# A change to a kernel

A Trainium2 kernel in raw Bass. Each change is traced through the code before it is run; then its result is given, and at the end why.

## The inputs

From the reference program:

~~~python
D_MODEL = 1024
BATCH = 1
SEQ = 256
DEPTH = 2
CTX_LEN = 256
GRID_W = 64
HALF_W = D_MODEL // 2
OUT_W = 2 * HALF_W
NA_HEADS = 8
NA_HD = HALF_W // NA_HEADS
NA_WIN_ROWS = 8
NA_WIN_COLS = 16
DN_HEADS = 4
DN_DK = HALF_W // DN_HEADS
DN_DV = DN_DK
WA_HEADS = 8
WA_KV_HEADS = 2
WA_GROUP = WA_HEADS // WA_KV_HEADS
WA_HD = HALF_W // WA_HEADS
WINDOW = 128
SSD_HEADS = 8
SSD_HD = HALF_W // SSD_HEADS
SSD_INNER = SSD_HEADS * SSD_HD
SSD_GROUPS = 2
SSD_STATE = 128
CHUNK = 64
CONV_K = 5
ROPE_BASE = 10000.0
EPS = 1e-6
NEG_INF = -1e30
FF_DENSE = 2816
N_EXPERTS = 8
TOP_K = 2
FF_EXPERT = 3584
N_EVEN = (DEPTH + 1) // 2
N_ODD = DEPTH // 2
EV_SIZES = (NA_HEADS * NA_HD, NA_HEADS * NA_HD, NA_HEADS * NA_HD, DN_HEADS * DN_DK, DN_HEADS * DN_DK, DN_HEADS * DN_DV, DN_HEADS * DN_DV, 4 * DN_HEADS)
EV_IN = sum(EV_SIZES)
OD_IN = sum(OD_SIZES)
kernel_name = 'hybrid_natten_deltanet_swa_ssd_moe_dit'
F32 = jnp.float32
~~~

The reference program's inputs, by name, type and shape:

~~~text
x: float32 [1, 256, 1024]
c: float32 [1, 1024]
ctx: float32 [1, 256, 1024]
c_ctx: float32 [1024]
ada_w: float32 [2, 1024, 6144]
ada_b: float32 [2, 6144]
norm_w: float32 [2, 4, 1024]
ev_w_in: float32 [1, 1024, 3600]
ev_w_out: float32 [1, 1024, 1024]
na_rpb: float32 [1, 8, 15, 31]
dn_conv: float32 [1, 5, 1536]
dn_a_log: float32 [1, 2, 4]
dn_dt_bias: float32 [1, 2, 4]
dn_norm: float32 [1, 128]
ffn_w1: float32 [1, 1024, 2816]
ffn_w3: float32 [1, 1024, 2816]
ffn_w2: float32 [1, 2816, 1024]
od_w_in: float32 [1, 1024, 2320]
od_w_out: float32 [1, 1024, 1024]
wa_sink: float32 [1, 8]
ssd_conv: float32 [1, 5, 1024]
ssd_a_log: float32 [1, 2, 8]
ssd_dt_bias: float32 [1, 2, 8]
ssd_d: float32 [1, 8]
ssd_norm: float32 [1, 512]
moe_router: float32 [1, 1024, 8]
moe_w1: float32 [1, 8, 1024, 3584]
moe_w3: float32 [1, 8, 1024, 3584]
moe_w2: float32 [1, 8, 3584, 1024]
~~~

## The kernel

This version passes the check below. Parts that the changes do not touch are left out, as marked.

~~~python
from contextlib import ExitStack
import concourse.bass as bass
from concourse import mybir
F32 = mybir.dt.float32
F32R = mybir.dt.float32r
U32 = mybir.dt.uint32
ALU = mybir.AluOpType
ACT = mybir.ActivationFunctionType
AX = mybir.AxisListType
P = 128
D = 1024
KD = D // P
LAT, CTX = 256, 256
T = 4
# ... lines 15 to 18 left out
E, FE = 8, 3584
EPS = 1e-6
TAPS = 5
# ... lines 22 to 30 left out
def build(nc, t, out):
    with ExitStack() as ctx:
# ... lines 33 to 35 left out
        def sb_split(name, width, shape=None, parts=None):
            at = (nc.sbuf_base + 31) // 32 * 32
# ... lines 38 to 42 left out
        def rounded(v):
            width, parts = twins[v.tensor.name]
            for a, b, twin in parts:
                if a <= v.offset < b:
                    return bass.AP(tensor=twin, offset=v.offset - a, ap=[[b - a, v.ap[0][1]]] + [list(x) for x in v.ap][1:])
        stage_sems = []
        def sem(name):
            s = nc.alloc_semaphore(name=name)
            stage_sems.append(s)
            return s
        bank = [ctx.enter_context(nc.psum_tensor(f"bank{i}", [P, 512], F32)) for i in range(8)]
        def quad(i):
            return bank[i][:, :].rearrange("p (a b) -> p a b", a=4)
        X = sb_split("residual", T * D, [P, T, D])
# ... lines 57 to 85 left out
            def link(ins):
                chain[key][1] += 1
                ins.then_inc(chain[key][0], 1)
                eng.wait_ge(chain[key][0], chain[key][1])
            return link
        def high(act, hi, v):
            return act.activation(rounded(hi), v, ACT.Copy)
        def low(dve, v, hi):
            return dve.tensor_tensor(rounded(v), v, rounded(hi).bitcast(F32), ALU.subtract)
# ... lines 95 to 235 left out
        def attention(tag, pairs, qT, kT_of, v_of, bias_of, sink_of, prob, probT, pool_beside, act_beside, act_after, dve_beside, bias_ready=None, pe_beside=None, sp_beside=None):
# ... lines 237 to 247 left out
            with nc.Block() as block:
# ... lines 249 to 256 left out
                def _(pe):
                    def scores(i):
                        tile, c = pairs[i]
                        lo = lo_of(i)
# ... lines 261 to 273 left out
                    def turn(i):
                        for part in range(2):
                            pe.wait_ge(s_n, 2 * i + part + 1)
                            if i:
                                pe.wait_ge(s_tc, 2 * (i - 1) + part + 1)
                            for b in range(lo_of(i) // P, 4):
                                mm = pe.transpose(bank[4 + part][:, b * P:b * P + P], prob[:, i % 2, part, b * P:b * P + P], ident)
                            mm.then_inc(s_t, 1)
# ... lines 282 to 335 left out
                def _(act):
                    def expo(i, part):
                        lo, bias = lo_of(i), column(nm, i, part)
# ... lines 339 to 345 left out
                    def copy_t(i, part):
                        lo = lo_of(i)
# ... lines 348 to 386 left out
        with nc.Block() as block:
# ... lines 388 to 453 left out
            def _(pe):
# ... lines 455 to 467 left out
                def turn(k):
                    for i in range(4):
                        if k == 0:
                            pe.wait_ge(s_xa, i // 2 + 1) if i % 2 == 0 else pe.wait_ge(s_xv, 1 + (i + 1) // 2)
                        mm = pe.transpose(bank[k][:, i * P:(i + 1) * P], xn0[:, i, k * P:(k + 1) * P], ident)
                    mm.then_inc(s_tp, 1)
# ... lines 474 to 608 left out
            def _(dve):
                def split(p):
# ... lines 611 to 614 left out
                    elif p == WCH:
                        for g in range(2):
                            hi = wgh[:, :, 32 * g:32 * g + 8]
# ... lines 618 to 750 left out
        def columns_and_turns(tag, n_raw, raw, cols_out, n_g, gs, gc, ngc, gl, ekd, exps, after, turned):
# ... lines 752 to 755 left out
            with nc.Block() as block:
                @block.tensor
                def _(pe):
# ... lines 759 to 762 left out
                    def turn(j):
                        if j >= 4:
                            pe.wait_ge((s_kva, s_kvv)[j % 2], (j - 4) // 2 + 1)
                        for b, src in enumerate(turned[j][0]):
                            mm = pe.transpose(bank[4 + j % 4][:, b * P:b * P + P], src, ident)
                        mm.then_inc(s_kv, 1)
# ... lines 769 to 814 left out
        with nc.Block() as block:
# ... lines 816 to 819 left out
            def _(pe):
# ... lines 821 to 824 left out
                def turn(j):
                    if j >= 4:
                        pe.wait_ge((s_kva, s_kvv)[j % 2], (j - 4) // 2 + 1)
                    for b, src in enumerate(dn_turned[j][0]):
                        mm = pe.transpose(bank[4 + j % 4][:, b * P:b * P + P], src, ident)
                    mm.then_inc(s_kv, 1)
# ... lines 831 to 911 left out
        with nc.Block() as block:
# ... lines 913 to 916 left out
            def _(pe):
# ... lines 918 to 945 left out
                def first(j):
# ... lines 947 to 1112 left out
        S, VN = cut(12288, 2, 512), cut(13312, 2, 512)
# ... lines 1114 to 1127 left out
        def token_tail(tag, l, which, gate_lat, gate_ctx, base, s_y):
            s_ss, s_r, s_stt, s_xa, s_sx, s_rx, s_xna, s_xnv, s_tp, s_ma, s_mv, s_hi, s_lo = (sem(f"{tag}_{x}") for x in
# ... lines 1130 to 1192 left out
            def turn(pe, i):
                pe.wait_ge(s_xna, i + 1)
                pe.wait_ge(s_xnv, i + 1)
                for k in range(KD):
                    pe.transpose(quad(2 * i + k // 4)[:, k % 4, :], xn[:, i % 2, k * P:k * P + P], ident).then_inc(s_tp, 1)
# ... lines 1198 to 1211 left out
        s_h1, s_h3, s_sl, s_g, s_13h, s_13l = (sem(f"ffn_{x}") for x in ("h1", "h3", "silu", "gated", "w13_high", "w13_low"))
        s_dn, s_dy, s_dh, s_dl = (sem(f"ffn_{x}") for x in ("down", "down_y", "down_high", "down_low"))
# ... lines 1214 to 1445 left out
        FS = cut(7232, 8, NTOK)
# ... lines 1447 to 1467 left out
        CONV_POOL, CONV_DVE = (0, 2, 4), (1, 3, 5, 6, 7)
# ... lines 1469 to 1476 left out
        with nc.Block() as block:
# ... lines 1478 to 1534 left out
            def _(pe):
# ... lines 1536 to 1542 left out
                def up(n, m, tok):
                    for k in range(KD):
                        w = (W13H[n % NS][:, m, k, :], W13[n % NS][:, m, k, :])
                        mm = split_matmul(pe, bank[4 * m + n % 2][:, tok], w, (hT[:, k, tok], catT[:, k, tok]), k == 0, k == KD - 1)
                    return mm
                def down(c, f, i, half):
                    x, o = tile_of[i], halves[half]
                    return split_matmul(pe, bank[2 * i + half][:, :], (gh(c)[:, f, x], GT[c][:, f, x]), (W2H[c % NS][:, f, o], W2[c % NS][:, f, o]),
                                        c == 0 and f == 0, c == NC - 1 and f == 1)
# ... lines 1552 to 1747 left out
            def _(dve):
# ... lines 1749 to 1757 left out
                def split_od(p):
                    if p < OCH:
                        dve.wait_ge(s_odh, p + 1)
                        n = slice(0, od_cols(p))
                        low(dve, WI[p % NOD][:, :, n], WIH[p % NOD][:, :, n]).then_inc(s_odl, 1)
# ... lines 1763 to 1775 left out
                for n in range(NF):
                    split_13(n + 2)
                    dve.wait_ge(s_sl, n + 1)
# ... lines 1779 to 1807 left out
                def rope(c):
                    src = rope_src(c)
# ... lines 1810 to 1813 left out
                    dve.tensor_tensor(src, rt[:, 0, :], rt[:, 1, :], ALU.add).then_inc(s_rd, 1)
                    dve.wait_ge(s_rd, c + 1)
                def convolve_channels(channels):
                    dve.wait_ge(s_csp, 1)
                    for c in channels:
                        dve.wait_ge(*od_copies(9 + c))
                        a, at_ = conv_halves(FS[:, c, :]), TAPS * CONV_DVE.index(c)
                        for k in range(TAPS):
                            if k == 0:
                                dve.tensor_scalar(a, CS[:, c, :, 0:256], SSDCONV(0, c), None, ALU.mult).then_inc(s_cd, 1)
                            else:
                                dve.wait_ge(s_cd, at_ + k)
# ... lines 1826 to 1874 left out
        s_h0, s_xs, s_st, s_hd, s_h, s_ld, s_lx, s_cb, s_mt, s_mu, s_yd, s_yo, s_yv, s_xd = (sem(f"ssd_{x}") for x in
# ... lines 1876 to 1884 left out
        def w1_high(act, k):
            act.wait_ge(s_wo1[k], 16)
            high(act, WO1H[k], WO1[k]).then_inc(s_w1h, 1)
        def w1_low(dve, k):
            dve.wait_ge(s_w1h, k + 1)
            low(dve, WO1[k], WO1H[k]).then_inc(s_w1l, 1)
        def cat1_low(dve, part):
            ks = slice(4 * part, 4 * part + 4)
            dve.wait_ge(s_c1h, part + 1)
            low(dve, catT[:, ks, lat1], hT[:, ks, lat1]).then_inc(s_c1l, 1)
        def ssd_pool(pool):
            pool.memset(H, 0.0).then_inc(s_h0, 1)
            pool.wait_ge(s_h0, 1)
            for n, (i, d, tile) in enumerate(ssd_steps):
                if n < 6:
                    if n >= 2:
                        pool.wait_ge(s_st, n - 1)
                    pool.tensor_tensor(heads(XS[:, n % 2, :], 8), heads(XT1[:, tile, :], 8), spread(hcol(DTD, tile, d), 8, HD), ALU.mult).then_inc(s_xs, 1)
# ... lines 1903 to 1907 left out
        def ssd_pe(pe):
            for n, (i, d, tile) in enumerate(ssd_steps):
# ... lines 1910 to 1938 left out
                if n < 6:
                    pe.wait_ge(s_xs, n + 1)
# ... lines 1941 to 1945 left out
        def ssd_act(act):
            high(act, hT[:, 0:4, lat1], catT[:, 0:4, lat1]).then_inc(s_c1h, 1)
# ... lines 1948 to 2013 left out
        def norm_act(act):
# ... lines 2015 to 2029 left out
            high(act, hT[:, 4:8, lat1], catT[:, 4:8, lat1]).then_inc(s_c1h, 1)
# ... lines 2031 to 2041 left out
        def out1_front(pe, i):
# ... lines 2043 to 2045 left out
            for k in range(4):
                pe.wait_ge(s_w1l, k + 1)
                for half in range(2):
                    o = slice(512 * half, 512 * half + 512)
                    split_matmul(pe, bank[2 * i + half][:, :], (hT[:, k, x], catT[:, k, x]), (WO1H[k][:, o], WO1[k][:, o]), k == 0, False)
        xn1, tmp1, ysq1 = cut(0, 2, D), cut(2048, D), cut(3072, 2, 512)
        wr = cut(28672, KD, E)
# ... lines 2053 to 2057 left out
        ixf, ee, tot = sm[:, 128:144], sm[:, 144:160], sm[:, 160:176]
        base, placed, rowf = sm[:, 176:192], sm[:, 192:224], sm[:, 224:228]
        most = sb("most_tokens", [1, 1], mybir.dt.int32)
# ... lines 2061 to 2068 stand in the diff
        rows_in = catT[:, 0:2, :].rearrange("p a b -> p (a b)")
        silu_h, prod, prodTh, prodTl = hT[:, 0:2, :], hT[:, 2:4, :], hT[:, 4:6, :], catT[:, 5:7, :]
# ... lines 2071 to 2077 left out
        early = [X[:, 2, :], X[:, 3, :], xn1[:, 0, :], xn1[:, 1, :]]
# ... lines 2079 to 2081 left out
        s_out = sem("result_stored")
        def at(e, times, add):
# ... lines 2084 to 2091 stand in the diff
            for e in range(E):
                body(e)
        def is_first(e):
            return e == 0
        def is_last(e):
            return e == E - 1
        def turns_before(e, add=0):
# ... lines 2099 to 2136 stand in the diff
            def turn_bank_free(pe, e, i):
                if not (is_first(e) and i < 0):
                    pe.wait_ge(s_mf, turns_before(e, i - 1))
                return turn_bank(e, i)
            def gather(pe, e, i, g):
                b = turn_bank_free(pe, e, i)
                for k in range(4):
                    kk = 4 * g + k
                    mm = pe.transpose(quad(b)[:, k, :], rows_in[:, kk * P:kk * P + P], ident)
                mm.then_inc(s_ms, 1)
            def gathered_high(act, e, i, g, q, modulated):
                act.wait_ge(s_ms, turns_before(e, i + 1))
                for k in range(4):
                    kk = 4 * g + k
                    ins = act.activation(xl[q][:, kk, :], quad(turn_bank(e, i))[:, k, :], ACT.Identity,
                                         bias=shift1[:, kk:kk + 1], scale=scale1[:, kk:kk + 1])
                ins.then_inc(s_vx, 1)
                act.wait_ge(s_vx, modulated + 1)
                act.activation(rounded(xh[q][:, 4 * g:4 * g + 4, :]), xl[q][:, 4 * g:4 * g + 4, :], ACT.Copy).then_inc(s_mh, 1)
            def gathered_low(dve, e, i, g, q):
                dve.wait_ge(s_mh, turns_before(e, i + 1))
                v = slice(4 * g, 4 * g + 4)
                low(dve, xl[q][:, v, :], xh[q][:, v, :]).then_inc(s_mf, 1)
            if r == 0:
# ... lines 2161 to 2169 left out
                halves = [slice(0, 512), slice(512, 1024)]
                tile_of = [slice(0, P), slice(P, 2 * P)]
                def front_sp(sp):
# ... lines 2173 to 2182 stand in the diff
                    out1_front(pe, 1)
                    norm_pe(pe)
                    pe.wait_ge(s_c1l, 2)
                    for i in range(2):
                        for half, o in enumerate(halves):
# ... lines 2188 to 2209 left out
                    pe.matmul(bank[1][:, 0:8], cst("before"), sel[:, 0:8], start=True, stop=True)
                    pe.matmul(bank[1][:, 8:16], cst("before"), sel[:, 8:16], start=True, stop=False)
# ... lines 2212 to 2215 left out
                    for g in range(2):
                        for k in range(4):
                            for i in range(2):
                                mm = pe.matmul(quad(turn_bank(0, g - 2))[:, k, :], xn1[:, i, (4 * g + k) * P:(4 * g + k + 1) * P], disp0[:, i, :], start=(i == 0), stop=(i == 1))
                        mm.then_inc(s_ms, 1)
# ... lines 2221 to 2227 stand in the diff
                        for half in range(2):
                            act.wait_ge(s_y, 2 * i + half + 1)
                            act.activation(ysq1[:, half, :], bank[2 * i + half][:, :], ACT.Square, accum_out=ss[:, 2 * i + half:2 * i + half + 1]).then_inc(s_ss, 1)
                    def normed(i):
                        for half, h in enumerate(halves):
                            act.wait_ge(s_xa, 2 * i + half + 1)
                            act.activation(G[:, i, h], X[:, i, h], ACT.Square, accum_out=ssx[:, 2 * i + half:2 * i + half + 1]).then_inc(s_sx, 1)
                        act.wait_ge(s_rx, i + 1)
                        act.activation(xn1[:, i, halves[0]], X[:, i, halves[0]], ACT.Copy, scale=rx[:, i:i + 1]).then_inc(s_xna, 1)
# ... lines 2237 to 2243 left out
                    squares(1)
# ... lines 2245 to 2251 stand in the diff
                        gathered_high(act, 0, g - 2, g, 0, g)
                def front_dve(dve):
# ... lines 2254 to 2260 stand in the diff
                            dve.wait_ge(s_xa, 2 * i)
                        for half, h in enumerate(halves):
                            dve.scalar_tensor_tensor(tmp1[:, h], bank[2 * i + half][:, :], rr[:, i:i + 1], G[:, 2, h], ALU.mult, ALU.mult).then_inc(s_stt, 1)
                        for half, h in enumerate(halves):
                            dve.wait_ge(s_stt, 2 * i + half + 1)
                            dve.tensor_tensor(X[:, i, h], X[:, i, h], tmp1[:, h], ALU.add).then_inc(s_xa, 1)
                        dve.wait_ge(s_rx, i + 1)
                        dve.tensor_scalar(xn1[:, i, halves[1]], X[:, i, halves[1]], rx[:, i:i + 1], None, ALU.mult).then_inc(s_xnv, 1)
                    def pick(i):
                        a, io = slice(8 * i, 8 * i + 8), cst("iota")[:, 0:8]
# ... lines 2271 to 2292 left out
                    link(dve.tensor_copy(pos, bank[1][:, 0:16]))
# ... lines 2294 to 2300 stand in the diff
                    link(dve.tensor_tensor(pos, pos, base, ALU.add))
                    every = lambda v, j: v.rearrange("p (i a e) -> p i a e", i=2, a=j)
                    link(dve.tensor_tensor(every(placed, 2), every(oh, 2), every(pos, 1).to_broadcast([P, 2, 2, 8]), ALU.mult))
                    link(dve.tensor_reduce(rowf, placed.rearrange("p (a e) -> p a e", e=8), AX.X, ALU.add))
                    dve.tensor_copy(row_of[:, :], rowf).then_inc(s_ix, 1)
                    link(dve.tensor_reduce(tot[:, 0:1], bank[1][:, 16:24], AX.X, ALU.max))
                    dve.tensor_copy(most[:, :], tot[0:1, 0:1])
                    dve.wait_ge(s_e1, 1)
                    link(dve.tensor_scalar(ee[:, 2:4], ee[:, 0:2], 1.0, None, ALU.add))
                    link(dve.reciprocal(ee[:, 4:6], ee[:, 2:4]))
# ... lines 2311 to 2360 left out
                out_bank = [[bank[1], bank[2]], [bank[3], bank[4]]]
                def last_pe_front(pe):
# ... lines 2363 to 2367 left out
                    for half, h in enumerate(halves):
                        pe.matmul(out_bank[0][half][:, :], ident, early[0][:, h], start=True, stop=False)
                def last_pe(pe):
                    pe.wait_ge(s_md, 1)
                    for i in range(2):
                        for half, h in enumerate(halves):
                            if i == 0:
# ... lines 2375 to 2381 stand in the diff
                        for half, h in enumerate(halves):
                            if i == 0:
                                act.wait_ge(s_d7, half + 1)
                                v = out_bank[0][half][:, :]
# ... lines 2386 to 2388 left out
                            act.activation(silu_h[:, half, :], v, ACT.Square, accum_out=fse[:, 2 * i + half:2 * i + half + 1]).then_inc(s_sq7, 1)
                            if half == 0 or i == 0:
                                act.wait_ge(s_sq7, 2 * i + half + 1)
                def last_pool(pool):
                    link = linker(pool, "pool")
                    for i in range(2):
                        pool.wait_ge(s_sq7, 2 * i + 2)
                        link(pool.tensor_tensor(rre[:, i:i + 1], fse[:, 2 * i:2 * i + 1], fse[:, 2 * i + 1:2 * i + 2], ALU.add))
# ... lines 2397 to 2403 stand in the diff
                        dve.wait_ge(s_sq7, half + 1)
                        dve.tensor_tensor(early[1][:, h], out_bank[0][half][:, :], G[:, 3, h], ALU.mult).then_inc(s_tg, 1)
                    dve.wait_ge(s_ea, 2)
                    for half, h in enumerate(halves):
                        dve.wait_ge(s_d7, half + 3)
                        dve.tensor_tensor(early[2][:, h], out_bank[1][half][:, :], early[2][:, h], ALU.add).then_inc(s_sum, 1)
                    for i in range(2):
                        if i == 1:
                            for half, h in enumerate(halves):
# ... lines 2413 to 2415 left out
                        for half, h in enumerate(halves):
                            dve.wait_ge(s_tg, 2 * i + half + 1)
                            dve.scalar_tensor_tensor(result[i][:, h], early[2 * i + 1][:, h], rre[:, i:i + 1], X[:, i, h], ALU.mult, ALU.add).then_inc(s_res, 1)
                def last_sp(sp):
                    for i in range(2):
                        for half, h in enumerate(halves):
                            sp.wait_ge(s_res, 2 * i + half + 1)
# ... lines 2423 to 2442 stand in the diff
                    fetch_rows(pool, 0)
                    pool.wait_ge(s_ms, 2)
            with nc.Block() as block:
# ... lines 2446 to 2480 stand in the diff
                        for j in range(4):
                            mm = pe.transpose(quad(b)[:, j, :], prod[:, (parity(e) + n) % 2, j * P:j * P + P], ident)
                        mm.then_inc(s_ms, 1)
                    def down(e, i, n):
                        c = n % NB
                        if c == 0 and not is_first(e):
# ... lines 2487 to 2495 stand in the diff
                                hi = rounded(prodTh[:, (parity(e) + n) % 2, x])
                                lo = rounded(prodTl[:, (parity(e) + n) % 2, x])
                                st, sp_ = c == 0 and jj == 0, c == NB - 1 and jj == 3
                                for half in range(2):
                                    o = slice(half * 512, half * 512 + 512)
# ... lines 2501 to 2530 stand in the diff
                    if r == 0:
                        last_pe_front(pe)
                    down(E - 1, NB, NB - 1)
# ... lines 2534 to 2536 left out
                def _(act):
# ... lines 2538 to 2578 stand in the diff
                        last_act(act)
                    else:
                        copy_y(E)
                @block.gpsimd
                def _(pool):
# ... lines 2584 to 2586 left out
                    if r == 0:
# ... lines 2588 to 2594 stand in the diff
                            pool.wait_ge(s_y7v, 1)
# ... lines 2596 to 2599 left out
                        if r == 0 and is_last(e):
# ... lines 2601 to 2603 left out
                        if r == 0 and e == E - 2:
                            early_rows(pool)
                @block.vector
                def _(dve):
                    def turned_low(e, i, n):
                        dve.wait_ge(s_mh, turns_before(e, i + 1))
# ... lines 2610 to 2641 stand in the diff
        full = nc.values_load(most[0:1, 0:1], engines=mybir.ALL_ENGINES, min_val=0, max_val=LAT)
        with nc.If(full > P):
# ... lines 2644 to 2647 left out
            with nc.Block() as block:
# ... lines 2649 to 2666 left out
                def _(dve):
# ... lines 2668 to 2671 left out
                    for i in range(2):
                        dve.wait_ge(s_fr, i + 1)
                        link(dve.scalar_tensor_tensor(xn1[:, i, :], ACC[:, i, :], fs[:, i:i + 1], G[:, 3, :], ALU.mult, ALU.mult))
                        dve.tensor_tensor(X[:, i, :], X[:, i, :], xn1[:, i, :], ALU.add).then_inc(s_fx, 1)
                @block.sync
                def _(sp):
                    sp.wait_ge(s_out, 64)
                    for i in range(2):
                        sp.wait_ge(s_fx, i + 1)
                        sp.dma_start(out.rearrange("(t p) d -> p t d", p=P)[:, i, :], X[:, i, :]).then_inc(s_out2, 16)
# ... lines 2682 to 2686 left out
def shape_constants():
# ... lines 2688 to 2706 left out
    for p in range(P):
        dd = p % 64
        at = (pos // 64 if dd < 32 else pos % 64).astype(np.float32)
# ... lines 2710 to 2752 left out
    for name, axis in (("od_w_in", 1), ("od_w_out", 0)):
# ... lines 2754 to 2764 left out
~~~

## The check

Each version is built for the chip and then run in the instruction-level simulator with its race detector on. The run must end, and the outputs must be finite and agree with the reference within bounds. A version can fail by a data race, a semaphore race, a deadlock, NaN or inf, wrong values, a read of memory that it has not written, or a refusal by the build. The simulator fills memory that was never written with NaN and refuses most reads of bytes that still belong to an earlier tile. The race detector takes semaphore waits and drains, with what follows from them, as order. Queue order serves between TensorE's matmuls and transposes, except in the row-tile case below; on another engine it does not order a compute instruction's write after an earlier compute instruction's read, whatever the distance. It also counts as data races, when nothing orders them, two engines on one PSUM bank and 32-partition quadrant, reads included; two matmuls from different row tiles of one tiling mode into one bank and quadrant; and two Pool instructions in which different Q7 cores both read or both write the same 16 partitions, the cores being counted from each operand's start partition. A wait on an engine's compute instruction covers its earlier compute instructions. Most reads of SBUF or PSUM bytes last written under another tensor's name are refused, padding included.

## Change 1, to the kernel above

~~~diff
--- before.py
+++ after.py
@@ -2061,8 +2061,30 @@
         NB = FE // 512
         RAW = [cut(4096 + s * 4096, 2048) for s in range(6)]
         HIGH = [cut(4096 + s * 4096 + 2048, 2048) for s in range(6)]
-        def half_view(v, kind):
-            return v.rearrange("p (k f) -> p k f", k=4) if kind < 2 else v.rearrange("p (j n) -> p j n", j=2)
+        NU, LEAD = 4, 3
+        def chunks_of(u):
+            return (2 * u, 2 * u + 1) if u < NU - 1 else (NB - 1,)
+        def ups_of(u):
+            return 4 if u < NU - 1 else 2
+        def unit_before(e, u):
+            return (e, u - 1) if u else (e - 1, NU - 1) if e else None
+        PIECES = []
+        up_at, down_at = {}, {}
+        for _e in range(E + 1):
+            for _u in range(NU if _e < E else 1):
+                if _e < E:
+                    for _kind in range(2):
+                        up_at[_kind, _e, _u] = len(PIECES)
+                        PIECES += [(_kind, _e, _u, p) for p in range(ups_of(_u))]
+                if unit_before(_e, _u):
+                    eb, ub = unit_before(_e, _u)
+                    for c in chunks_of(ub):
+                        down_at[NB * eb + c] = len(PIECES)
+                        PIECES += [(2, eb, c, h) for h in range(2)]
+        NPIECE = len(PIECES)
+        def piece_view(v, i):
+            kind, _, u, _ = PIECES[i]
+            return v.rearrange("p (k f) -> p k f", k=4 if kind < 2 and u == NU - 1 else 2)
         xh = [cut(2048 + q * 1024, KD, P) for q in range(2)]
         xl = [G[:, 4 + q, :].rearrange("p (k s) -> p k s", k=KD) for q in range(2)]
         disp0 = X[:, 2, 0:2 * P].rearrange("p (i s) -> p i s", i=2)
@@ -2084,8 +2106,6 @@
             return times * e + add
         def parity(e):
             return e % 2
-        def chunk_before(e, c):
-            return (e, c - 1) if c else (e - 1 if isinstance(e, int) else (e[0], e[1] - 1), NB - 1)
         def at_expert(v, e):
             return v[:, e:e + 1]
         def over_experts(eng, body):
@@ -2099,38 +2119,35 @@
             return 2 + add if is_first(e) else at(e, 9, add + 1)
         def turn_bank(e, i):
             return 4 + (i if is_first(e) else parity(e) + 1 + i) % 2
-        def gathers(c, last):
-            return [c - 4] if c in (4, 5) and not last else []
-        def slot(kind, e, n, h):
-            return h if kind == 2 and is_last(e) and n == NB - 1 else 2 * kind + h
         def experts(r):
             tag = f"moe{r}"
             s_w = [sem(f"{tag}_w_{i}") for i in range(6)]
-            s_hi = [sem(f"{tag}_high_{i}") for i in range(3)]
-            s_lo = [sem(f"{tag}_low_{i}") for i in range(3)]
-            s_used = [sem(f"{tag}_used_{i}") for i in range(3)]
+            s_hi, s_lo, s_used = (sem(f"{tag}_piece_{x}") for x in ("high", "low", "used"))
             s_sl, s_pr, s_ms, s_mh, s_mf, s_yc, s_ys, s_yfree, s_xs, s_vx = (sem(f"{tag}_{x}") for x in
                 ("silu", "gated", "turned", "turned_high", "turned_free", "y_copied", "y_stored", "y_free", "rows_in", "modulated"))
-            def load(sp, kind, e, c):
+            def load(sp, i):
+                kind, e, n, p = PIECES[i]
                 src = at_expert((w1e, w3e, w2e)[kind], e).rearrange("p a k f -> p (a k) f")
-                for h in range(2):
-                    part = src[:, 4 * h:4 * h + 4, c * 512:c * 512 + 512] if kind < 2 else src[:, 4 * c + 2 * h:4 * c + 2 * h + 2, :]
-                    s = slot(kind, e, c, h)
-                    if s != 2 * kind + h:
-                        sp.wait_ge(s_used[0], 2 * NB * E - 1 + h)
-                    elif NB * e + c:
-                        sp.wait_ge(s_used[kind], at(e, 2 * NB, 2 * c + h - 1))
-                    sp.dma_start(half_view(RAW[s], kind), part).then_inc(s_w[s], 16)
-            def high_weights(act, kind, e, n, halves_of=(0, 1)):
-                for h in halves_of:
-                    s = slot(kind, e, n, h)
-                    act.wait_ge(s_w[s], at(e, 16 * NB, 16 * (n + 1)) if s == 2 * kind + h else 16 * NB * E + 16)
-                    high(act, HIGH[s], RAW[s]).then_inc(s_hi[kind], 1)
-            def low_weights(dve, kind, e, n, halves_of=(0, 1)):
-                for h in halves_of:
-                    s = slot(kind, e, n, h)
-                    dve.wait_ge(s_hi[kind], at(e, 2 * NB, 2 * n + h + 1))
-                    low(dve, RAW[s], HIGH[s]).then_inc(s_lo[kind], 1)
+                if kind == 2:
+                    part = src[:, 4 * n + 2 * p:4 * n + 2 * p + 2, :]
+                elif n < NU - 1:
+                    part = src[:, 2 * p:2 * p + 2, 1024 * n:1024 * n + 1024]
+                else:
+                    part = src[:, 4 * p:4 * p + 4, 1024 * n:1024 * n + 512]
+                if i >= 6:
+                    sp.wait_ge(s_used, i - 5)
+                sp.dma_start(piece_view(RAW[i % 6], i), part).then_inc(s_w[i % 6], 16)
+            rounded_to, lowered_to = [0], [0]
+            def highs_to(act, n):
+                for i in range(rounded_to[0], min(n, NPIECE)):
+                    act.wait_ge(s_w[i % 6], 16 * (i // 6) + 16)
+                    high(act, HIGH[i % 6], RAW[i % 6]).then_inc(s_hi, 1)
+                    rounded_to[0] = i + 1
+            def lows_to(dve, n):
+                for i in range(lowered_to[0], min(n, NPIECE)):
+                    dve.wait_ge(s_hi, i + 1)
+                    low(dve, RAW[i % 6], HIGH[i % 6]).then_inc(s_lo, 1)
+                    lowered_to[0] = i + 1
             def fetch_rows(pool, e):
                 a = e * LAT + r * P
                 pool.dma_start(rows_in, expert_in[a:a + P, :]).then_inc(s_xs, 16)
@@ -2173,10 +2190,11 @@
                     ssd_sp(sp)
                     sp.wait_ge(s_yd, 8)
                     sp.dma_start(wr, t["moe_router"].rearrange("(k p) e -> p k e", p=P)).then_inc(s_wr, 16)
-                    load(sp, 0, 0, 0)
+                    load(sp, 0)
+                    load(sp, 1)
                     sp.wait_ge(s_y, 4)
-                    load(sp, 1, 0, 0)
-                    load(sp, 2, 0, 0)
+                    for i in range(2, 6):
+                        load(sp, i)
                 def front_pe(pe):
                     ssd_pe(pe)
                     out1_front(pe, 0)
@@ -2221,7 +2239,7 @@
                 def front_act(act):
                     ssd_act(act)
                     norm_act(act)
-                    high_weights(act, 0, 0, 0)
+                    highs_to(act, 2)
                     def squares(i):
                         if i:
                             act.wait_ge(s_ss, 2 * i)
@@ -2245,7 +2263,7 @@
                     modulate(0, range(KD))
                     normed(1)
                     modulate(1, range(4))
-                    high_weights(act, 1, 0, 0)
+                    highs_to(act, 4)
                     act.wait_ge(s_lv, 1)
                     act.activation(ee[:, 0:2], ee[:, 0:2], ACT.Exp).then_inc(s_e1, 1)
                     for g in range(2):
@@ -2254,7 +2272,7 @@
                     link = linker(dve, "dve")
                     ssd_dve(dve)
                     norm_dve(dve)
-                    low_weights(dve, 0, 0, 0)
+                    lows_to(dve, 2)
                     def add(i):
                         dve.wait_ge(s_r, i + 1)
                         if i:
@@ -2294,7 +2312,7 @@
                     for i in range(2):
                         ins = dve.tensor_scalar(disp0[:, i, :], cst("iota"), pos[:, 8 * i:8 * i + 1], sel[:, 8 * i:8 * i + 1], ALU.is_equal, ALU.mult)
                     ins.then_inc(s_dp, 1)
-                    low_weights(dve, 1, 0, 0)
+                    lows_to(dve, 4)
                     for g in range(2):
                         gathered_low(dve, 0, g - 2, g, 0)
                     dve.wait_ge(s_bs, 2)
@@ -2375,7 +2393,7 @@
                                 pe.wait_ge((s_y7a, s_y7v)[half], 1)
                             pe.matmul(out_bank[i][half][:, :], token_of[:, i, :], ysb[:, h], start=(i == 1), stop=True).then_inc(s_d7, 1)
                 def last_act(act):
-                    act.wait_ge(s_used[2], 2 * NB * E)
+                    act.wait_ge(s_used, NPIECE)
                     act.wait_ge(s_yfree, E)
                     act.activation(ysb[:, halves[0]], bank[6][:, :], ACT.Copy).then_inc(s_y7a, 1)
                     for i in range(2):
@@ -2397,7 +2415,7 @@
                         link(pool.tensor_scalar(rre[:, i:i + 1], rre[:, i:i + 1], 1.0 / D, EPS, ALU.mult, ALU.add))
                         pool.tensor_tensor(rre[:, i:i + 1], rre[:, i:i + 1], mhalf[:, 0:1], ALU.pow).then_inc(s_rr7, 1)
                 def last_dve(dve):
-                    dve.wait_ge(s_used[2], 2 * NB * E)
+                    dve.wait_ge(s_used, NPIECE)
                     dve.wait_ge(s_yfree, E)
                     dve.tensor_copy(ysb[:, halves[1]], bank[7][:, :]).then_inc(s_y7v, 1)
                     for half, h in enumerate(halves):
@@ -2423,20 +2441,18 @@
                             sp.dma_start(out.rearrange("(t p) d -> p t d", p=P)[:, i, h], result[i][:, h]).then_inc(s_out, 16)
             else:
                 def front_sp(sp):
-                    for kind in range(3):
-                        load(sp, kind, 0, 0)
+                    for i in range(6):
+                        load(sp, i)
                 def front_pe(pe):
                     pe.wait_ge(s_xs, 16)
                     for g in range(2):
                         gather(pe, 0, g - 2, g)
                 def front_act(act):
-                    high_weights(act, 0, 0, 0)
-                    high_weights(act, 1, 0, 0)
+                    highs_to(act, 4)
                     for g in range(2):
                         gathered_high(act, 0, g - 2, g, 0, g)
                 def front_dve(dve):
-                    low_weights(dve, 0, 0, 0)
-                    low_weights(dve, 1, 0, 0)
+                    lows_to(dve, 4)
                     for g in range(2):
                         gathered_low(dve, 0, g - 2, g, 0)
                 def front_pool(pool):
@@ -2446,35 +2462,27 @@
                 @block.sync
                 def _(sp):
                     front_sp(sp)
-                    def body(e):
-                        first = is_first(e)
-                        for c in range(1 if first else 0, NB):
-                            load(sp, 0, e, c)
-                            load(sp, 1, e, c)
-                            if c:
-                                if not (first and c == 1):
-                                    load(sp, 2, e, c - 1)
-                            else:
-                                load(sp, 2, e - 1, NB - 1)
-                    over_experts(sp, body)
-                    load(sp, 2, E - 1, NB - 1)
+                    for i in range(6, NPIECE):
+                        load(sp, i)
                     if r == 0:
                         last_sp(sp)
                 @block.tensor
                 def _(pe):
-                    def up(e, c, kind, out_bank):
-                        q = parity(e)
-                        for h in range(2):
-                            s = 2 * kind + h
-                            pe.wait_ge(s_lo[kind], at(e, 2 * NB, 2 * c + h + 1))
-                            wh, wl = rounded(half_view(HIGH[s], kind)), rounded(half_view(RAW[s], kind))
-                            for k in range(4):
-                                kk = 4 * h + k
+                    def up(e, u, kind):
+                        q, at_ = parity(e), up_at[kind, e, u]
+                        for i in range(at_, at_ + ups_of(u)):
+                            pe.wait_ge(s_lo, i + 1)
+                            wh, wl = rounded(piece_view(HIGH[i % 6], i)), rounded(piece_view(RAW[i % 6], i))
+                            rows_of = KD // ups_of(u)
+                            for k in range(rows_of):
+                                kk = rows_of * (i - at_) + k
                                 hi, lo = rounded(xh[q][:, kk, :]), rounded(xl[q][:, kk, :])
-                                pe.matmul(out_bank, hi, wh[:, k, :], start=(kk == 0), stop=False)
-                                pe.matmul(out_bank, hi, wl[:, k, :], start=False, stop=False)
-                                mm = pe.matmul(out_bank, lo, wh[:, k, :], start=False, stop=(kk == KD - 1))
-                            mm.then_inc(s_used[kind], 1)
+                                for n, c in enumerate(chunks_of(u)):
+                                    b, o = bank[2 * kind + (q + c) % 2][:, :], slice(512 * n, 512 * n + 512)
+                                    pe.matmul(b, hi, wh[:, k, o], start=(kk == 0), stop=False)
+                                    pe.matmul(b, hi, wl[:, k, o], start=False, stop=False)
+                                    mm = pe.matmul(b, lo, wh[:, k, o], start=False, stop=(kk == KD - 1))
+                            mm.then_inc(s_used, 1)
                     def turn(e, i, n):
                         b = turn_bank_free(pe, e, i)
                         pe.wait_ge(s_pr, at(e, NB, n + 1))
@@ -2487,9 +2495,9 @@
                             pe.wait_ge(s_yc, at(e, 1, 0))
                         pe.wait_ge(s_mf, turns_before(e, i + 1))
                         for h in range(2):
-                            pe.wait_ge(s_lo[2], at(e, 2 * NB, 2 * n + h + 1))
-                            s = slot(2, e, n, h)
-                            wh, wl = rounded(half_view(HIGH[s], 2)), rounded(half_view(RAW[s], 2))
+                            w = down_at[NB * e + n] + h
+                            pe.wait_ge(s_lo, w + 1)
+                            wh, wl = rounded(piece_view(HIGH[w % 6], w)), rounded(piece_view(RAW[w % 6], w))
                             for j in range(2):
                                 jj = 2 * h + j
                                 x = slice(jj * P, jj * P + P)
@@ -2501,30 +2509,32 @@
                                     pe.matmul(bank[6 + half][:, :], hi, wh[:, j, o], start=st, stop=False)
                                     pe.matmul(bank[6 + half][:, :], hi, wl[:, j, o], start=False, stop=False)
                                     mm = pe.matmul(bank[6 + half][:, :], lo, wh[:, j, o], start=False, stop=sp_)
-                            mm.then_inc(s_used[2], 1)
+                            mm.then_inc(s_used, 1)
                     def body(e):
-                        first, last = is_first(e), is_last(e)
                         i = 0
-                        pe.wait_ge(s_mf, 2 if first else turns_before(e, 0))
-                        for c in range(NB):
-                            lagged = not (first and c == 0)
-                            if not (first and c < 2):
-                                pe.wait_ge(s_sl, at(e, NB, c - 1))
-                            up(e, c, 0, bank[(parity(e) + c) % 2][:, :])
-                            if lagged:
-                                turn(e, i, c - 1)
+                        pe.wait_ge(s_mf, 2 if is_first(e) else turns_before(e, 0))
+                        for u in range(NU):
+                            before = unit_before(e, u)
+                            lagged = [c - NB * (before[0] != e) for c in chunks_of(before[1])] if before else []
+                            newest = NB * e + chunks_of(u)[-1]
+                            if newest >= 2:
+                                pe.wait_ge(s_sl, newest - 1)
+                            up(e, u, 0)
+                            i_turn = i
+                            for n in lagged:
+                                turn(e, i, n)
                                 i += 1
-                            if not (first and c < 2):
-                                pe.wait_ge(s_pr, at(e, NB, c - 1))
-                            up(e, c, 1, bank[2 + (parity(e) + c) % 2][:, :])
-                            i_turn = i - 1
-                            for g in gathers(c, last):
-                                if g == 0:
-                                    pe.wait_ge(s_xs, at(e, 16, 16 + 16 * r))
-                                gather(pe, e, i, g)
-                                i += 1
-                            if lagged:
-                                down(e, i_turn, c - 1)
+                            if newest >= 2:
+                                pe.wait_ge(s_pr, newest - 1)
+                            up(e, u, 1)
+                            if u == 2 and not is_last(e):
+                                pe.wait_ge(s_xs, at(e, 16, 16 + 16 * r))
+                                for g in range(2):
+                                    gather(pe, e, i, g)
+                                    i += 1
+                            for n in lagged:
+                                down(e, i_turn, n)
+                                i_turn += 1
                     front_pe(pe)
                     over_experts(pe, body)
                     turn(E - 1, NB, NB - 1)
@@ -2538,41 +2548,40 @@
                     def turned_high(e, i, n):
                         act.wait_ge(s_ms, turns_before(e, i + 1))
                         if NB * e + n >= 2:
-                            act.wait_ge(s_used[2], at(e, 2 * NB, 2 * n - 2))
+                            act.wait_ge(s_used, down_at[NB * e + n - 2] + 2)
                         act.activation(rounded(prodTh[:, (parity(e) + n) % 2, :]), bank[turn_bank(e, i)][:, :], ACT.Copy).then_inc(s_mh, 1)
                     def copy_y(e):
-                        act.wait_ge(s_used[2], at(e, 2 * NB, 0))
+                        act.wait_ge(s_used, down_at[NB * e - 1] + 2)
                         act.wait_ge(s_yfree, at(e, 1, 0))
                         for half in range(2):
                             ins = act.activation(ysb[:, half * 512:half * 512 + 512], bank[6 + half][:, :], ACT.Copy)
                         ins.then_inc(s_yc, 1)
                     def body(e):
-                        first, last = is_first(e), is_last(e)
                         i = 0
-                        for c in range(NB):
-                            if not (first and c == 0):
-                                eb, cb = chunk_before(e, c)
-                                high_weights(act, 2, eb, cb, (0,))
-                                turned_high(e, i, c - 1)
-                                high_weights(act, 2, eb, cb, (1,))
+                        for u in range(NU):
+                            before = unit_before(e, u)
+                            lagged = [c - NB * (before[0] != e) for c in chunks_of(before[1])] if before else []
+                            up3 = up_at[1, e, u]
+                            highs_to(act, up3 + LEAD)
+                            act.wait_ge(s_used, up3)
+                            for c in chunks_of(u):
+                                if NB * e + c >= 2:
+                                    act.wait_ge(s_pr, NB * e + c - 1)
+                                act.activation(silu_h[:, (parity(e) + c) % 2, :], bank[(parity(e) + c) % 2][:, :], ACT.Silu).then_inc(s_sl, 1)
+                            for n in lagged:
+                                turned_high(e, i, n)
                                 i += 1
-                            act.wait_ge(s_used[0], at(e, 2 * NB, 2 * c + 2))
-                            if not (first and c < 2):
-                                act.wait_ge(s_pr, at(e, NB, c - 1))
-                            act.activation(silu_h[:, (parity(e) + c) % 2, :], bank[(parity(e) + c) % 2][:, :], ACT.Silu).then_inc(s_sl, 1)
-                            if not (last and c == NB - 1):
-                                high_weights(act, 0, e, c + 1)
-                                high_weights(act, 1, e, c + 1)
-                            if c == 0 and not first:
+                            highs_to(act, up3 + ups_of(u) + LEAD)
+                            if u == 2 and not is_last(e):
+                                for g in range(2):
+                                    gathered_high(act, e, i, g, 1 - parity(e), at(e, 2, 2 + g))
+                                    i += 1
+                            highs_to(act, up3 + ups_of(u) + 2 * len(lagged) + LEAD)
+                            if u == 0 and e:
                                 copy_y(e)
-                            for g in gathers(c, last):
-                                gathered_high(act, e, i, g, 1 - parity(e), at(e, 2, 2 + g))
-                                i += 1
                     front_act(act)
                     over_experts(act, body)
-                    high_weights(act, 2, E - 1, NB - 1, (0,))
                     turned_high(E - 1, NB, NB - 1)
-                    high_weights(act, 2, E - 1, NB - 1, (1,))
                     if r == 0:
                         act.wait_ge(s_mt, 1)
                         act.activation(token_of, bank[0][:, 0:2 * P].rearrange("p (i s) -> p i s", i=2), ACT.Copy).then_inc(s_md, 1)
@@ -2588,7 +2597,7 @@
                         early_weights(pool)
                     for e in range(E):
                         if e + 2 < E:
-                            pool.wait_ge(s_ms, turns_before(e, NB if e == 0 else NB + 1))
+                            pool.wait_ge(s_ms, turns_before(e, NB - 1 if e == 0 else NB))
                             fetch_rows(pool, e + 2)
                         if r == 0 and is_last(e):
                             pool.wait_ge(s_y7a, 1)
@@ -2610,32 +2619,29 @@
                         x = (parity(e) + n) % 2
                         dve.tensor_tensor(rounded(prodTl[:, x, :]), bank[turn_bank(e, i)][:, :], rounded(prodTh[:, x, :]).bitcast(F32), ALU.subtract).then_inc(s_mf, 1)
                     def body(e):
-                        first, last = is_first(e), is_last(e)
                         i = 0
-                        for c in range(NB):
-                            if not (first and c == 0):
-                                eb, cb = chunk_before(e, c)
-                                low_weights(dve, 2, eb, cb, (0,))
-                                turned_low(e, i, c - 1)
-                                low_weights(dve, 2, eb, cb, (1,))
+                        for u in range(NU):
+                            before = unit_before(e, u)
+                            lagged = [c - NB * (before[0] != e) for c in chunks_of(before[1])] if before else []
+                            up3 = up_at[1, e, u]
+                            lows_to(dve, up3 + LEAD)
+                            for n in lagged:
+                                turned_low(e, i, n)
                                 i += 1
-                            more = not (last and c == NB - 1)
-                            if more:
-                                low_weights(dve, 0, e, c + 1)
-                            dve.wait_ge(s_sl, at(e, NB, c + 1))
-                            dve.wait_ge(s_used[1], at(e, 2 * NB, 2 * c + 2))
-                            x = (parity(e) + c) % 2
-                            dve.tensor_tensor(prod[:, x, :], silu_h[:, x, :], bank[2 + x][:, :], ALU.mult).then_inc(s_pr, 1)
-                            if more:
-                                low_weights(dve, 1, e, c + 1)
-                            for g in gathers(c, last):
-                                gathered_low(dve, e, i, g, 1 - parity(e))
-                                i += 1
+                            lows_to(dve, up3 + ups_of(u) + LEAD)
+                            dve.wait_ge(s_used, up3 + ups_of(u))
+                            for c in chunks_of(u):
+                                dve.wait_ge(s_sl, NB * e + c + 1)
+                                x = (parity(e) + c) % 2
+                                dve.tensor_tensor(prod[:, x, :], silu_h[:, x, :], bank[2 + x][:, :], ALU.mult).then_inc(s_pr, 1)
+                            if u == 2 and not is_last(e):
+                                for g in range(2):
+                                    gathered_low(dve, e, i, g, 1 - parity(e))
+                                    i += 1
                     front_dve(dve)
                     over_experts(dve, body)
-                    low_weights(dve, 2, E - 1, NB - 1, (0,))
+                    lows_to(dve, NPIECE)
                     turned_low(E - 1, NB, NB - 1)
-                    low_weights(dve, 2, E - 1, NB - 1, (1,))
                     if r == 0:
                         last_dve(dve)
         experts(0)
~~~

### Trace

1. Hunks in order.
   - Helpers: `half_view` goes. `NU, LEAD`, `chunks_of`, `ups_of`, `unit_before`, `PIECES`, `up_at`, `down_at`, `piece_view` come.
   - `chunk_before`, `gathers` and `slot` go. Lists `s_hi`, `s_lo`, `s_used` become single semaphores. `load`, `highs_to`, `lows_to` are indexed by piece.
   - Fronts for r=0 and r=1: loads 0 to 5, highs and lows to 4, for r=0 to 2 first.
   - `last_act`, `last_dve`: wait `s_used >= NPIECE`.
   - SP: one loop over pieces. PE: units of two chunks on banks 0-3, turns on banks 4/5, downs on banks 6/7.
   - ACT and DVE bodies work by unit. The Pool threshold on `s_ms` changes.

2. Piece table, with `NB` = 7. Units hold chunks (0,1), (2,3), (4,5), (6).
   - Expert 0: u0 0-3 and 4-7; u1 8-11, 12-15, downs 16-19; u2 20-23, 24-27, downs 28-31; u3 32-33, 34-35, downs 36-39.
   - Expert 1: u0 40-43, 44-47, down of chunk 6 at 48-49.
   - Expert 7: starts at 292; u3 326-327, 328-329, downs 330-333. The `_e == E` pass adds 334-335, so NPIECE = 336.
   - PE calls `up(e,u,0)`, `up(e,u,1)`, then the lagged downs, so `s_used` rises in exactly this order.

3. Do shapes fit? Up pieces are 2 rows of 1024, or 4 rows of 512 for u3; downs are 2 rows of 1024. All are 2048 wide. `rows_of` is 2 or 4, so `kk` ends at 2*3+1 = 7 or 4*1+3 = 7, and `start`/`stop` fall once per bank. Chunks 4,5 end at column 3072 and u3 takes 3072-3584. Sizes agree.

4. Slot reuse. `load(i)` waits `s_used >= i-5`, meaning piece i-6 is consumed. `highs_to` waits `s_w[i%6] >= 16*(i//6)+16`; for piece 6 that is 32, and its DMA followed the use of piece 0. `low` waits `s_hi >= i+1`, PE waits `s_lo >= i+1`. Only one DMA per slot semaphore is in flight, as the Trainium skill's DMA page demands. Each of the three piece semaphores has one incrementing engine. Front loads and roundings occupy slots 0,1 then 2,3 under the same waits as the removed lines. Pieces 4,5 are rounded after `front_act`, behind a DMA that followed `s_y >= 4`.

5. Can two groups now share a bank? `up` writes `bank[2*kind + (q+c)%2]`. A two-chunk unit opens groups in two different banks, so `start` in one does not clear the other; the Trainium skill's PSUM page puts the clear at one bank. NB is odd, so the bank alternates with the global chunk number.

6. Is a PSUM reader overtaken? PE waits `s_sl >= newest-1` before kind 0, covering silus through newest-2. Expert 0 u1: newest 3, wait 2, chunks 0,1 read. u3: newest 6, wait 5, chunk 4 read; chunk 5 may still be read, in the other bank. Expert 1 u0: newest 8, wait 7, chunk 6 read. `s_pr` does the same for banks 2,3. ACT waits `s_used >= up3` and DVE waits `up3+ups_of(u)`, so neither reads early.

7. Turn numbers. Expert 0: turns 0,1 (u1), 2,3 (u2), gathers 4,5, turns 6,7: 8 after the front's 2 gives 10 = 9*1+1. Expert 1: turn 0; 1,2; 3,4; gathers 5,6; 7,8: nine. Expert 7 has seven, and the tail uses i = 7. PE, ACT and DVE all keep turns before gathers in u2. The bank wait covers i-2 through `s_mf`. `i_turn` starts at the first lagged turn, so `down` waits for its own `prodTl`.

8. Is `prod` overwritten before PE transposes it? DVE runs `turned_low` for every lagged chunk before writing the unit's products. That waits `s_mh`, set after ACT's wait on `s_ms`. Chunk 2 overwrites chunk 0's slot after turn 0. Chunk 8 overwrites chunk 6's after expert 1's turn 0. `silu_h` is guarded by `s_pr >= g-1`. `prodTh` is guarded by `down_at[g-2]+2`; for global chunk 8 that names chunk 6, a down issued one unit earlier. `xh`/`xl[1-q]` are rewritten after a gather's `s_ms`, which covers the previous expert's matmuls.

9. `rows_in` refetch: the second gather completes count `turns_before(0,6)` for expert 0 and `turns_before(e,7)` after it. The new thresholds `NB-1` and `NB` are exactly 6 and 7.

10. Deadlock at the look-ahead? A high of piece j needs piece j-6 used.
    - Start: `highs_to(7)` needs pieces 4,5, already loaded, and piece 6, freed by piece 0; the front lowered 0-3.
    - Middle, expert 1 u1: kind 0 is 50-53, up3 = 54, downs 58-61. `highs_to(57)` needs `s_used >= 51`, PE's first up, which waits on earlier silus and on the low of piece 50, issued by `lows_to(51)` in u0. DVE `lows_to(57)` lets PE reach 54. Silus and `turned_high` then need only earlier products and downs. `highs_to(61)` needs 55: PE has turned and used piece 54, whose low exists. `lows_to(61)` lets PE finish 57. `highs_to(65)` needs 59, down piece 58, which is lowered; the down's `s_yc >= 1` came from `copy_y(1)` at the end of u0.

11. Unit u3 has only two pieces per kind, so its margin differs. Expert 0: up3 = 34; `highs_to(37)` needs `s_used >= 31`, a down piece of u2. PE reaches it after the u2 gathers, whose ACT work is already issued; DVE supplies the low of piece 30 from u2's `lows_to(31)`. `highs_to(39)` needs 33, then `highs_to(43)` needs 37, down piece 36, lowered by `lows_to(39)`. In u2, gather banks need `turned_low` of the two turns, issued before DVE's second `lows_to`. No cycle forms.

12. Tail: ACT `highs_to(337)` stops at 336 and needs `s_used >= 330`. DVE `lows_to(336)` frees downs 330-333, PE turns chunk 6, ACT and DVE split it, and the last down brings 336. The final down now sits in slots 4,5 instead of 0,1. `last_act` and `last_dve` wait for 336 before their printed work. The homes of `result` and `ysb` are left out.

13. `copy_y(e)` waits `down_at[NB*e-1]+2`: 50 for e = 1, the end of piece 49, and 336 for e = E. Banks 6,7 restart only after `s_yc`. Operands keep their former engines and memories, and no new storage is cut.

14. Weighing: no cycle, unguarded reuse or index error is found. The riskiest new access is the two-chunk `up` into both banks of a kind, closed by `if newest >= 2: pe.wait_ge(s_sl, newest - 1)` and its `s_pr` twin. The remaining risk is a left-out line that depends on the former slot of the last down. The forecast is a pass.

Verdict before the run: it passes the check (chance of passing: 87 in 100).

### Result

The version failed with a data race.

~~~text
PsumBankConflict: PSUM bank conflict (core 0): DVE READ(bank1) and the earlier PE WRITE(bank1) both use PSUM bank 1, partitions 0-31, and nothing orders them: the earlier instruction is PE instruction #5108 and engine DVE is only synchronized with PE instructions through #5090.
Prior Instruction I-10487 :  PE Matmult out=[dt.float32@bank1_set:[[512, 128], [1, 512]]] in=[dt.float32r@arena_r8192_54_set+2560:[[8192, 128], [1, 512]], dt.float32r@gate_rows_r0_50_set+4352:[[6144, 128], [1, 128]]] start_tensor_calc=False stop_tensor_calc=False tile_size=(128, 128) tile_position=(0, 0) 
Current Instruction I-17018 : DVE TensorReduce out=[dt.float32@small_set+288:[[640, 128], [1, 1]]] in=[dt.float32@bank1_set+16:[[512, 128], [1, 8]]] op=AluOpType.max axis=AxisListType.X  update:S[dve_chain]++1
~~~

## Trying a fix

The message pairs DVE's later read of `bank1`, the `tensor_reduce` of `bank[1][:, 16:24]` in `front_dve`, with PE's earlier write #5108; DVE has synchronized with PE only through #5090. Formerly chunk 1 first wrote `bank[1]` behind lows issued in DVE's body, after that reduce. Now `for n, c in enumerate(chunks_of(u))` writes chunks 0 and 1 together. Expert 0's `up` needs only `s_mf` at 2 and the lows of pieces 0-3, all supplied before DVE waits for `s_bs` and reduces. Step 6 guarded only readers inside the expert loop. A repair can hold PE's first unit until the reduce has read. The copy into `most` already waits for the reduce through `link`, so it can signal PE without moving the write of `tot`. Bank 3's printed readers precede the gathered lows; the `r == 1` front prints no such read.

~~~diff
--- before.py
+++ after.py
@@ -2124,4 +2124,5 @@
             s_w = [sem(f"{tag}_w_{i}") for i in range(6)]
             s_hi, s_lo, s_used = (sem(f"{tag}_piece_{x}") for x in ("high", "low", "used"))
+            s_count_read = sem(f"{tag}_count_read") if r == 0 else None
             s_sl, s_pr, s_ms, s_mh, s_mf, s_yc, s_ys, s_yfree, s_xs, s_vx = (sem(f"{tag}_{x}") for x in
                 ("silu", "gated", "turned", "turned_high", "turned_free", "y_copied", "y_stored", "y_free", "rows_in", "modulated"))
@@ -2237,4 +2238,5 @@
                                 mm = pe.matmul(quad(turn_bank(0, g - 2))[:, k, :], xn1[:, i, (4 * g + k) * P:(4 * g + k + 1) * P], disp0[:, i, :], start=(i == 0), stop=(i == 1))
                         mm.then_inc(s_ms, 1)
+                    pe.wait_ge(s_count_read, 1)
                 def front_act(act):
                     ssd_act(act)
@@ -2323,5 +2325,5 @@
                     dve.tensor_copy(row_of[:, :], rowf).then_inc(s_ix, 1)
                     link(dve.tensor_reduce(tot[:, 0:1], bank[1][:, 16:24], AX.X, ALU.max))
-                    dve.tensor_copy(most[:, :], tot[0:1, 0:1])
+                    dve.tensor_copy(most[:, :], tot[0:1, 0:1]).then_inc(s_count_read, 1)
                     dve.wait_ge(s_e1, 1)
                     link(dve.tensor_scalar(ee[:, 2:4], ee[:, 0:2], 1.0, None, ALU.add))
~~~

PE waits at the end of the `r == 0` front, after both dispatch groups have signalled `s_ms`, so DVE can finish its gathered lows and the reduce without any expert matmul. One semaphore is added where the change removed several. The remaining risks are a left-out producer of `s_bs` that needs expert work, which looks unlikely, a later PSUM read in the left-out rest of `front_dve`, and a second fault in the unit schedule that this race hid. Chance of passing: 82 in 100.

The patched version passed the check.

The pass confirms that ordering PE's first unit after DVE's read removes the race; the patched version was not run on a chip. It orders slightly more than needed: the three matmuls into bank 0 that stand before the first one into bank 1 also wait, and PE waits for the copy into `most`, not for the reduce alone. Chunk 0's other matmuls follow that first one into bank 1 in PE's program order, so they would wait in any case. "Bank 3's printed readers precede the gathered lows" holds only for the front: DVE's products and `last_dve`'s `out_bank[1][0]` read it later.

## Why change 1 failed

The deciding rule is the stated check's: two engines on one PSUM bank and 32-partition quadrant need an order. Before the change, `s_lo[0]` >= 3 gave it for bank 1. A chip could be harmed: by the Trainium skill's PSUM page an overlap raises `PSUM_COLLISION` and mostly returns wrong data. Matmuls to columns 0-511 also overwrite the counts in columns 16-23, which decide `nc.If(full > P)`.

The trace in hindsight. Step 6 went wrong. It tested `if newest >= 2: pe.wait_ge(s_sl, newest - 1)` for later units but not for expert 0 u0, where `newest` is 1 and neither the `s_sl` nor the `s_pr` wait is issued. It considered only silu and product readers, as if banks 0-3 held nothing else live. Step 5 had noted that a two-chunk unit opens two banks, and never asked who still read bank 1 when the first opened.

No step walked `front_dve` past its `gathered_low` calls. Comparing the removed `s_lo[0]` threshold for chunk 1, 2*1+0+1 = 3, with the new `s_lo` >= 1 for piece 0 would have shown the lost order.

Step 14 is therefore false in finding no unguarded reuse and in calling the two-chunk `up` closed by the `newest >= 2` waits. The piece numbers, turn counts and look-ahead thresholds in steps 2, 7 and 9 to 12 recount correctly. Steps 11 and 12 each name a wrong source for a low, without harm. In step 11 down piece 36 is already lowered by `lows_to(37)`, which stops after piece 36, and not by `lows_to(39)`. In step 12 the body's `lows_to(331)` and `lows_to(333)` have already lowered pieces 330 to 332, so of the downs 330-333 only 333 waits for `lows_to(336)`. The patched version leaves that schedule as it was, and it passed.

To carry over. When a loop's first trip starts writing a PSUM bank that it formerly reached one trip later, list every access that another engine makes to that bank in the same partition quadrants in the prologue, and check that each is ordered before the first write, by the increment that releases it or by a wait of its own. An old weight-ready wait may have been the only order.
